# A change to a kernel

A Trainium2 kernel in raw Bass. Each change is traced through the code before it is run; then its result is given, and at the end why.

## The inputs

From the reference program:

~~~python
D_MODEL = 1024
BATCH = 1
SEQ = 512
DEPTH = 1
GRID_W = 64
CTX_LEN = 256
MIX_WIDTH = D_MODEL
HG_WIDTH = MIX_WIDTH // 2
HG_HEADS = 4
HG_KDIM = 128
HG_KEYS = HG_HEADS * HG_KDIM
HG_VDIM = HG_WIDTH // HG_HEADS
SC_WIDTH = MIX_WIDTH - HG_WIDTH
CONV_W = 3
CHUNK = 32
N_EXPERTS = 16
EC_CAPACITY = 2
EXPERT_DFF = 2 * D_MODEL
N_MOD = 6
EPS = 1e-6
IN_COLS = 3 * HG_KEYS + 2 * HG_WIDTH + 3 * SC_WIDTH
D_MIX = D_MODEL
HEAD_DIM = 64
RWKV_HEADS = 6
D_RWKV = RWKV_HEADS * HEAD_DIM
DECAY_LORA = 64
AAA_LORA = 64
GATE_LORA = 128
RWKV_LNX_EPS = 64e-5
MOBA_HEADS = 6
D_MOBA = MOBA_HEADS * HEAD_DIM
MOBA_BLOCK = 256
MOBA_TOPK = 3
MOBA_QCHUNK = 32
GMLP_GROUPS = 4
D_GMLP = GMLP_GROUPS * HEAD_DIM
GMLP_CHUNK = 128
D_FF = ((8 * D_MODEL // 3 + 255) // 256) * 256
NORM_EPS = 1e-6
A_COLS = 3 * D_RWKV + DECAY_LORA + AAA_LORA + GATE_LORA
B_COLS = 3 * D_MOBA
C_COLS = 2 * D_GMLP
D_IN = A_COLS + B_COLS + C_COLS
_first_inputs = second_inputs
_narrow_inputs = second_inputs
def setup_inputs(seed=0):
    out = dict(first_inputs(seed))
    for name, value in second_inputs(seed + 1).items():
        if name != "x":
            out[name + "_2"] = value
    for name, value in third_inputs(seed + 2).items():
        if name != "x":
            out[name + "_3"] = value
    return out
def setup_inputs(seed=0):
    import zlib
    import numpy as np
    out = dict(_drawn_inputs(seed))
    spreads = {}
    factors = {}
    for name, (base, spread) in spreads.items():
        noise = np.random.default_rng([zlib.crc32(name.encode()), seed]).standard_normal(out[name].shape)
        drawn = base * np.exp(spread * noise) if base else spread * noise
        out[name] = jnp.asarray(drawn.astype(out[name].dtype))
    for name, factor in factors.items():
        out[name] = (out[name] * factor).astype(out[name].dtype)
    return out
~~~

## The kernel

This version passes the check below. Parts that the changes do not touch are left out, as marked.

~~~python
from contextlib import ExitStack
import numpy as np
import concourse.bass as bass
from concourse import mybir
F32 = mybir.dt.float32
U32 = mybir.dt.uint32
I32 = mybir.dt.int32
ALU = mybir.AluOpType
ACT = mybir.ActivationFunctionType
AX = mybir.AxisListType
P = 128
D = 1024
# ... lines 13 to 70 left out
EXP_START = CHUNK0["experts"]
EXP_END = EXP_START + EXPERTS * EXP_CHUNKS
EXP_RING = 6
LENT0 = CHUNK0["wout2"] - 1
LENT1 = CHUNK0["wout2"] + 1
def slot_use(g):
    held = lambda slot: EXP_START // RING + (slot < EXP_START % RING)
    if g < EXP_START:
        return g % RING, g // RING + 1
    if g < EXP_END:
        n = g - EXP_START
        if n in LENT_ONCE:
            return LENT_ONCE[n], 1
        m = {4: 3, 6: 4, 7: 5}.get(n, n if n < 3 else n - len(LENT_ONCE))
        if m % EXP_RING < RING:
            return RING + m % EXP_RING, m // EXP_RING + 1
        slot = (EXP_START + m % EXP_RING) % RING
        return slot, held(slot) + m // EXP_RING + 1
    m = g - EXP_END
    slot = (EXP_START + 1 + m) % RING
    last = (EXPERTS * EXP_CHUNKS - len(LENT_ONCE)) // EXP_RING
    return slot, held(slot) + last + (slot == EXP_START % RING) + m // RING + 1
LENT_ONCE = {3: 6, 5: 7}
SCATTERED = (41, 42, 43, 50, 51, 52, 14, 15)
def deep_blocks(k_tiles):
    return [(k, min(4, (k_tiles - k) // 2)) for k in range(0, k_tiles, 8)]
def deep_places(k_tiles):
    places, chunk, at = {}, 0, 0
    for p in range(4):
        for b, (_, n) in enumerate(deep_blocks(k_tiles)):
            if at + 4 * n > WT:
                chunk, at = chunk + 1, 0
            places[p, b] = chunk, at
            at += 4 * n
    return places
VECTORS = [
    ("c2", 16), ("b_ada", 48), ("norm_mix", 8), ("norm_ffn", 8), ("norm_final", 8), ("lb", 16),
    ("hg_norm", 1), ("conv1", 12), ("w_router", 128),
    ("pre_mix", 8), ("mu", 11), ("w0", 3), ("a0", 3), ("k_k", 3), ("k_a", 3), ("r_k", 3),
    ("lnx_g", 3), ("lnx_b", 3), ("ln_g", 2), ("ln_b", 2), ("post_mix", 8), ("pre_ffn", 8),
    ("post_ffn", 8), ("w2a2", 384), ("g2", 384), ("ws", 512), ("bs", 256),
    ("mix_pre3", 8), ("q_norm", 3), ("kv_norm", 2), ("conv3", 248), ("conv_b", 8), ("ln3_g", 8),
    ("ln3_b", 8), ("b_pw2", 8), ("mix_post3", 8), ("mlp_pre3", 8), ("mlp_post3", 8),
]
# ... lines 115 to 120 stand in the diff
def offsets(parts):
    at, out = 0, {}
    for name, n in parts:
        out[name] = (at, n)
        at += n
    return out, at
VOFF, NV = offsets(VECTORS)
COFF, NC = offsets(CONSTANTS)
SILU_DONE, LORA_IN, ROTARY = 1, 2, 3
CONTEXT_KEYS, LOW_RANK = 1, 2
KEY_SUMS, Y_SUMS, CONV_SUM = 0, 3, 6
LEVELS_IN, POSITIONS_IN = 16, 32
class Semaphores:
    def __init__(self, nc, stack):
        self.nc, self.stack, self.known, self.seen = nc, stack, {}, {}
    def __getitem__(self, name):
        if name not in self.known:
            self.known[name] = self.stack.enter_context(self.nc.semaphore(name))
        return self.known[name]
    def next(self, reader, name, step=1):
        self.seen[reader, name] = self.seen.get((reader, name), 0) + step
        return self.seen[reader, name]
def three_blocks(nc, x_in, ctx_in, vec_in, const_in, levels_in, pos_in, w_in, out):
    with ExitStack() as stack:
        S = Semaphores(nc, stack)
        sb = lambda name, shape, dt=F32: stack.enter_context(nc.sbuf_tensor(name, shape, dt))
        ring = sb("ring", [P, RING, WT, P])
        X = sb("X", [P, KD, T])
        H = sb("H", [P, KD, T])
        A = sb("A", [P, ARENA, T])
        vec = sb("vec", [P, NV])
        con = sb("con", [P, NC])
        small = sb("small", [P, 512])
        PS = stack.enter_context(nc.psum_tensor("PS", [P, 8, T], F32))
        def vcol(name, j, n=1):
            return vec[:, VOFF[name][0] + j:VOFF[name][0] + j + n]
        def ccol(name, j=0, n=1):
            return con[:, COFF[name][0] + j:COFF[name][0] + j + n]
        ident, ones, ones64 = ccol("ident", 0, P), ccol("ones", 0, P), ccol("ones64", 0, P)
        eps = ccol("eps", 0)
        mean = ccol("mean", 0, P)
        MOD = small[:, 0:96].rearrange("p (m w) -> p m w", w=2)
        GM = small[:, 96:112].rearrange("p (k w) -> p k w", w=2)
        GF = small[:, 112:120]
        LB, OMLB = small[:, 120:128], small[:, 128:136]
        GAIN12 = small[:, 136:144]
        SILU_C = small[:, 136:152].rearrange("p (k w) -> p k w", w=2)
# ... lines 168 to 218 left out
        def weight_tile(name, n, wide=1):
            g = CHUNK0[name] + n // WT
            if n % WT == 0:
                chunk_loaded(nc.tensor, g)
            v = slot_view(slot_use(g)[0])[:, n % WT:n % WT + wide, :]
            return v.rearrange("p a b -> p (a b)") if wide > 1 else v[:, 0, :]
        def products(name, fs, k_tiles, moving, out_width=T, tile0=0):
            begun = False
            for f in fs:
                bank = open_bank(name, f)
                for k in range(k_tiles):
                    n = tile0 + (f - fs[0]) * k_tiles + k
                    mm = nc.tensor.matmul(bank[:, 0:out_width], weight_tile(name, n), moving(k),
# ... lines 232 to 255 left out
        def first_products(pe, name, raw, sums, norm_at=4):
            base = S.next("pe", "raw", 8) - 8
            banks = [open_bank(name, f) for f in range(4)]
            for k in range(8):
                pe.wait_ge(S["raw"], base + k + 1)
                for f in range(4):
                    mm = nc.tensor.matmul(banks[f], weight_tile(name, 8 * f + k), raw(k), start=k == 0, stop=k == 7)
# ... lines 263 to 270 left out
        def products_as_ready(pe, name, moving, signal):
            banks = [open_bank(name, f) for f in range(4)]
            for k in range(8):
                pe.wait_ge(S[signal], k + 1)
                for f in range(4):
                    mm = nc.tensor.matmul(banks[f], weight_tile(name, 8 * f + k), moving(k), start=k == 0, stop=k == 7)
# ... lines 277 to 288 left out
        def first_products_by_halves(pe, name, raw, mean1):
            base = S.next("pe", "raw", 16) - 16
            banks = [open_bank(name, f) for f in range(4)]
            for h in range(2):
                for k in range(8):
                    pe.wait_ge(S["raw"], base + 8 * h + k + 1)
                    for f in range(4):
                        mm = nc.tensor.matmul(banks[f][:, half_of(h)], weight_tile(name, 8 * f + k),
# ... lines 297 to 306 left out
        half_of = lambda h: slice(TC * h, TC * h + TC)
# ... lines 308 to 314 left out
        def products_by_halves(pe, name, k_tiles, moving, sq, f0=0):
            products(name, range(f0, 7), k_tiles, moving, tile0=f0 * k_tiles)
            for h in range(2):
                for k in range(k_tiles):
                    n = 7 * k_tiles + k
                    mm = nc.tensor.matmul(PS[:, 4 + 3 * h, half_of(h)], weight_tile(name, n), moving(k)[:, half_of(h)],
# ... lines 321 to 326 left out
        def other_products(name, moving, nf):
            rounds = (nf - 4) // (RING * WT // 8)
            f0 = 4 + rounds * (RING * WT // 8)
            if rounds > 1:
                products_loop(name, moving, rounds, f0=4)
                products(name, range(f0, nf), 8, moving, tile0=8 * f0)
            else:
                products(name, range(4, nf), 8, moving, tile0=32)
        def blocks(v):
            return v[:, 0:4], v[:, 4:8], v[:, 8:12], v[:, 12:16]
        FAST, at = {}, 0
# ... lines 338 to 516 left out
        def deep_input(name, b, half, t):
            k0, n = DEEP[name]["blocks"][b]
            return A[:, k0 + half * n:k0 + half * n + n, half_of(t)]
# ... lines 520 to 586 left out
        def deep_dve(dve, name, gain):
# ... lines 588 to 592 left out
            def sums(p, b):
                k0, n = d["blocks"][b]
                q = nb * p + b
                x = lambda half, t: deep_input(name, b, half, t)
# ... lines 597 to 701 left out
        def link(eng, engine, ins):
            ins.then_inc(S[f"{engine}_step"], 1)
            eng.wait_ge(S[f"{engine}_step"], S.next(engine, f"{engine}_step"))
# ... lines 705 to 707 left out
        def norm_sum(pe, sq, n, bank, stat=None):
# ... lines 709 to 712 left out
        def norm_power(act, bank, r, width, eps_col=None, scale=None):
# ... lines 714 to 722 left out
        MROW = lambda n: A[:, 49, n % 4 * P:(n % 4 + 1) * P]
# ... lines 724 to 800 left out
        def first_tensor(pe):
# ... lines 802 to 817 left out
            for n, f in enumerate(ORDER1):
# ... lines 819 to 821 left out
                for k in range(8):
                    if n == 0:
                        pe.wait_ge(S["h_ready"], base + k + 1)
                    w = weight_tile("win1", n * 8 + k)
# ... lines 826 to 839 left out
            def context_tokens(u):
# ... lines 841 to 843 left out
                for tt in range(2):
                    nc.tensor.transpose(PS[:, 4 + u % 2, tt * P:(tt + 1) * P],
                                        CF[:, (4 * d + h) * TC + tt * P:(4 * d + h) * TC + (tt + 1) * P], ident)
                    mm = nc.tensor.transpose(PS[:, 4 + u % 2, (2 + tt) * P:(3 + tt) * P],
                                             CVAL[:, h * TC + tt * P:h * TC + (tt + 1) * P], ident)
# ... lines 849 to 865 left out
            for f in range(3):
                if f == 2:
                    output_turn(HEADS1 - 1)
                for k in (0, 1, 2, 4, 5, 6):
                    if f == k == 0:
                        banks = [open_bank("wout1", 0), open_bank("wout1", 1), open_bank("wout1", 2)]
                    nc.tensor.matmul(banks[f], weight_tile("wout1", 8 * f + k), A[:, k, :], start=k == 0, stop=False)
            pe.wait_ge(S["mixed1"], HEADS1)
            for f in range(3):
                for k in (3, 7):
                    mm = nc.tensor.matmul(banks[f], weight_tile("wout1", 8 * f + k), A[:, k, :], start=False, stop=k == 7)
# ... lines 877 to 885 left out
            def tokens_first(k):
                bank = open_bank("tok1", k)
                for tt in range(TT):
                    mm = nc.tensor.transpose(bank[:, tt * P:(tt + 1) * P], H[:, k, tt * P:(tt + 1) * P], ident)
                mm.then_inc(S["product"], 1)
            for f in range(3, 8):
                products("wout1", [f], 8, lambda k: A[:, k, :], tile0=8 * f)
# ... lines 893 to 912 left out
            for tt in range(TT):
                mm = nc.tensor.transpose(PS[:, 7, tt * EXPERTS:(tt + 1) * EXPERTS], LRAW[:, tt * P:(tt + 1) * P],
                                         ident[0:EXPERTS, 0:EXPERTS])
# ... lines 916 to 919 left out
            for tt in range(TT):
                mm = nc.tensor.transpose(PS[0:EXPERTS, 7, tt * P:(tt + 1) * P], AFF[:, tt, :], ident)
            mm.then_inc(S["routed_pe"], 1)
            for k in range(2, 8):
                tokens_first(k)
            for n in range(20, 24):
                if n == 22:
                    pe.wait_ge(S["mod"], mods(21))
                ada_unit(pe, n, 4 + n % 2, "ada_g", 16 * (n - 20))
                if n % 2:
                    pe.wait_ge(S["ada_rows"], n + 1)
                    ada_turn(pe, n - 1, 4)
                    ada_turn(pe, n, 4, P + 2)
            pe.wait_ge(S["mod"], mods(23))
            pe.wait_ge(S["routed_dve"], 4)
            for tt in range(TT):
                mm = nc.tensor.transpose(PS[:, 7, tt * EXPERTS:(tt + 1) * EXPERTS], PLACED[:, tt * P:(tt + 1) * P],
                                         ident[0:EXPERTS, 0:EXPERTS])
            mm.then_inc(S["routed_pe"], 1)
            all_drained(pe, "tok1", 8)
            pe.wait_ge(S["pick"], 1)
            for k in range(8):
                gather_tile(pe, k, first=k == 0)
            experts_tensor(pe)
            for k in range(8):
                combine_tile(pe, k, EXPERTS // 2, bank=6)
        TF, LF, PR, CU, RE = a(32), a(33), a(34), a(35), a(46)
        TK, KI, KE, OT, KET, OSQ = a(38), a(45), a(47), a(48), a(50), a(51)
        QD = (a(41), a(42))
        ST = (a(36), a(37), a(43), a(44))
        SC = lambda h, d: a(ZF + 4 * d + h)
        VT = lambda h: a(I1 + h)
        CTOK = (a(51), a(52))
        TOTAL = (small[:, 220:236], small[:, 236:252])
        OSUM, ORR = small[:, 192:196], small[:, 196:200]
        by_tile = lambda v: v.rearrange("p (a b) -> p a b", b=P)
        late_dest = lambda i: a(dest1(LATE1[i // 2][i % 2]))
        late_index = lambda f: next(2 * c + pair.index(f) for c, pair in enumerate(LATE1) if f in pair)
        CONV_AT = {2: 0, 3: 1, 5: 2}
        def chunk_at(u, m):
            return m if u % 2 == 0 else NCHUNK1 - 1 - m
        def tile_at(u, g):
            return g if u % 2 == 0 else TT - 1 - g
        def mods(n):
            return n - 6 if n < 16 else 10 if n < 18 else 11 if n < 20 else 12 if n < 22 else 13
# ... lines 965 to 988 stand in the diff
            dve.wait_ge(S["ada_turned"], n0 + units)
            mod = MOD[:, 2 * n0:2 * (n0 + units), :].rearrange("p (n h) w -> p n h w", h=2)
            bias = vcol("b_ada", 2 * n0, 2 * units).rearrange("p (n h) -> p n h", h=2)
            for half in range(2):
                v = nc.vector.tensor_tensor(mod[:, :, half],
                                            PS[:, bank + half, col:col + 2 * units].rearrange("p (n w) -> p n w", w=2),
                                            bias[:, :, half].unsqueeze(2).to_broadcast([P, units, 2]), ALU.add)
            v.then_inc(S["mod"], 1)
        def late_product(pe, c, j, ks):
            for k in ks:
                if k == 0:
                    if c == 0:
                        drained(pe, "win1", 24 + j)
                    elif j == 0:
                        pe.wait_ge(S["mod"], mods(7 + c))
                    else:
                        pe.wait_ge(S["late_out"], 2 * c)
                mm = nc.tensor.matmul(PS[:, j, :], weight_tile("mix1", c * WT + 8 * j + k), H[:, k, :],
                                      start=k == 0, stop=k == 7)
                if j == k == 0:
                    mm.then_inc(S["chunk_used"], 1)
            if k == 7:
                mm.then_inc(S["late"], 1)
        def late_unit(pe, c):
            pe.wait_ge(S["late_out"], 2 * c + 1)
            ada_unit(pe, 8 + c, 0, "mix1", c * WT + 16)
        def late_act(act, c):
            for j in range(2):
                act.wait_ge(S["late"], 2 * c + j + 1)
                func = ACT.Silu if LATE1[c][j] < 20 else ACT.Copy
                nc.scalar.activation(late_dest(2 * c + j), PS[:, j, :], func).then_inc(S["late_out"], 1)
        def linear_attention_tensor(pe):
            pe.wait_ge(S["cstate"], 8)
            def values(h):
                for tt in range(TT):
                    mm = nc.tensor.transpose(PS[:, 7, tt * P:(tt + 1) * P], A[:, I1 + h, tt * P:(tt + 1) * P], ident)
                mm.then_inc(S["head_turn"], 1)
            def output_turn(h):
                pe.wait_ge(S["o_tok"], 2 * h + 2)
                for tt in range(TT):
                    mm = nc.tensor.transpose(PS[:, 7, tt * P:(tt + 1) * P], OT[:, tt * P:(tt + 1) * P], ident)
                mm.then_inc(S["head_turn"], 1)
            def keys(u):
                pe.wait_ge(S["qk"], u + 1)
# ... lines 1033 to 1036 left out
                for tt in range(TT):
                    mm = nc.tensor.transpose(PS[:, 7, tt * P:(tt + 1) * P], KE[:, tt * P:(tt + 1) * P], ident)
                mm.then_inc(S["ke_t"], 1)
            def scores(u):
                pe.wait_ge(S["ctok_out"], 8 + u + 1)
                for tt in range(TT):
                    s = slice(tt * P, (tt + 1) * P)
                    mm = nc.tensor.matmul(PS[:, 7, s], KI[:, s], QD[u % 2][:, s], start=True, stop=True)
                mm.then_inc(S["scores"], 1)
            def keys_values(u):
                if u:
                    pe.wait_ge(S["kv_used"], u)
                for g in range(TT):
                    tt = tile_at(u, g)
                    for c in range(4):
                        rows = slice(CHUNK1 * c, CHUNK1 * (c + 1))
                        mm = nc.tensor.matmul(PS[:, 3 + c, tt * P:(tt + 1) * P], KET[rows, tt * P:(tt + 1) * P],
                                              VT(u // 2)[rows, tt * P:(tt + 1) * P], start=True, stop=True)
                mm.then_inc(S["kv"], 1)
            def within(u):
# ... lines 1057 to 1060 left out
                for tt in range(TT):
                    s = slice(tt * P, (tt + 1) * P)
# ... lines 1063 to 1135 left out
        def output_squares(act, h):
            act.wait_ge(S["o_tok"], 2 * h + 1)
            for tt in range(TT):
                s = slice(tt * P, (tt + 1) * P)
# ... lines 1140 to 1171 left out
        def running_sums_dve(dve, u):
            dve.wait_ge(S["logf"], u + 1)
            link(dve, "dve", nc.vector.tensor_tensor_scan(PR, ccol("reset", 0, T), LF, 0.0, ALU.mult, ALU.add))
# ... lines 1175 to 1194 left out
        def linear_attention_dve(dve):
            def masked_scores(u):
                dve.wait_ge(S["scores"], u + 1)
                mask = ccol("blk_le" if u % 2 == 0 else "blk_ge", 0, P).unsqueeze(1).to_broadcast([P, TT, P])
# ... lines 1199 to 1296 left out
        def gather_tile(pe, k, i=None, i0=0, first=False):
            half = k // 4
            if k % 4 == 0 and i is not None:
                pe.wait_ge(S["comb_out"], i * 8 + (8 * i0 + 7 + half))
            for tt in range(TT):
                mm = nc.tensor.matmul(PS[:, 2 + half, k % 4 * P:(k % 4 + 1) * P], HTOK[:, tt, k * P:(k + 1) * P],
# ... lines 1303 to 1327 left out
        def expert_pair_tensor(pe, i, i0):
            g0 = CHUNK0["experts"] + 2 * EXP_CHUNKS * i0
            for b in range(2):
# ... lines 1331 to 1343 left out
                def turn(c):
                    pe.wait_ge(S["hid"], at(4, c + 3))
                    pe.wait_ge(S["turned_out"], at(4, c + 1))
                    for j in range(4):
                        mm = nc.tensor.matmul(PS[:, 4 + c % 2, j * CAP:(j + 1) * CAP],
                                              HID[:, c, j * P:(j + 1) * P], ident[0:CAP, 0:CAP],
                                              start=True, stop=True)
                    mm.then_inc(S["hid_turned"], 1)
                def down(c):
# ... lines 1353 to 1356 left out
                    for j in range(4):
                        for half in range(2):
                            mm = nc.tensor.matmul(PS[CAP * half:CAP * (half + 1), 6 + half, :], HT[:, 4 * c + j, :],
                                                  expert_tile(slot, 8 * j + 4 * half),
# ... lines 1361 to 1418 left out
        def pick_dve(at):
            slots = ccol("iota", 1, CAP)
# ... lines 1421 to 1431 left out
        def expert_pair_dve(dve, i, i0):
            column = lambda n, w: bass.ds(i * 2 + (2 * i0 + n), w) if i0 else slice(n, n + w)
# ... lines 1434 to 1438 left out
            for b in range(2):
# ... lines 1440 to 1451 left out
                else:
                    dve.wait_ge(S["pair"], i + (i0 + 1))
                    nc.vector.tensor_scalar(PUT, ccol("iota", 0, T), PAIR[:, 0:1], PAIR[:, 1:2], ALU.is_equal, ALU.mult
                                            ).then_inc(S["put"], 1)
                dve.wait_ge(S["chunk_used"], expert_chunks(i, 2 * EXP_CHUNKS * i0 + EXP_CHUNKS * (b + 1)))
                for half in range(2):
                    v = nc.vector.tensor_copy(YS[CAP * b:CAP * (b + 1), half * T:(half + 1) * T],
                                              PS[CAP * half:CAP * (half + 1), 6 + half, :])
                v.then_inc(S["y_out"], 1)
        def first_act(act):
            act.wait_ge(S["c2_in"], 16)
            nc.scalar.activation(SILU_C.rearrange("p a b -> p (a b)"), vcol("c2", 0, 16), ACT.Silu).then_inc(S["act_once"], 1)
# ... lines 1464 to 1467 left out
            act.wait_ge(S["ctx_in"], 16)
            norm_squares(act, lambda k: CX[:, k, :], lambda k: HC[:, k, :], 8)
            norm_power(act, PS[:, 6, 0:TC], RC, D)
            act.wait_ge(S["c_dve"], 1)
            link(act, "act", nc.scalar.activation(LB, LBD, ACT.Sigmoid))
            nc.scalar.activation(OMLB, LB, ACT.Identity, scale=-1.0, bias=ccol("ones", 0)).then_inc(S["c_act"], 1)
            for e, (f, w) in enumerate(WIN1):
                if on_act(f):
                    bank, done = product_ready(act, "win1", e)
                    func = ACT.Copy if f < 4 else ACT.Sigmoid
                    dst = CZ[:, (f - 4) * TC:(f - 3) * TC] if w else a(dest1(f))
                    nc.scalar.activation(dst, bank[:, 0:TC] if w else bank, func).then_inc(done, 1)
                if f == 11 and w:
                    act.wait_ge(S["c_dve"], 2)
                    nc.scalar.activation(CL, CF, ACT.Ln).then_inc(S["c_act"], 1)
                if f == 3:
                    act.wait_ge(S["c_dve"], 3)
                    nc.scalar.activation(CF, CF, ACT.Exp).then_inc(S["c_act"], 1)
            log_act(act, 0)
            decays_act(act, 0)
            late_act(act, 0)
            for u in range(8):
                act.wait_ge(S["ctok"], u + 1)
                if u >= 2:
                    act.wait_ge(S["ckv"], u - 1)
                nc.scalar.activation(CTOK[u % 2], PS[:, 4 + u % 2, :], ACT.Copy).then_inc(S["ctok_out"], 1)
            linear_attention_act(act)
            for k in range(8):
                drained(act, "wout1", k)
                if k >= 3:
                    act.wait_ge(S["sq_sum"], max(1, k - 3))
                nc.scalar.activation(SQ1[k % 3], X[:, k, :], ACT.Square).then_inc(S["sq_tile"], 1)
            act.wait_ge(S["routed_pe"], 2)
            link(act, "act", nc.scalar.activation(RSTD1, PS[:, 5, 64:68], ACT.Ln, bias=eps, scale=1.0 / D))
            nc.scalar.activation(RSTD1, RSTD1, ACT.Exp, scale=-0.5).then_inc(S["rexp"], 1)
            act.wait_ge(S["routed_dve"], 2)
            nc.scalar.activation(AFF, AFF, ACT.Exp).then_inc(S["rexp"], 1)
            act.wait_ge(S["rexp"], 1)
            for k in range(8):
                bank, done = product_ready(act, "tok1", k)
                for tt in range(TT):
                    v = nc.scalar.activation(HTOK[:, tt, k * P:(k + 1) * P], bank[:, tt * P:(tt + 1) * P], ACT.Identity,
                                             scale=RSTD1[:, tt:tt + 1])
                v.then_inc(done, 1)
# ... lines 1512 to 1519 stand in the diff
                    act.wait_ge(S["ada_turned"], n + 1)
                    for m in (n - 1, n):
                        for half in range(2):
                            o = P + 2 * (m % 2)
                            v = nc.scalar.activation(MOD[:, 2 * m + half, :], PS[:, 4 + half, o:o + 2], ACT.Identity,
                                                     bias=vcol("b_ada", 2 * m + half))
                    v.then_inc(S["mod"], 1)
            act.wait_ge(S["gath"], 2)
            gathered_act(act)
            experts_act(act)
        def convolution_dve(dve, k):
            grid = lambda t: t.rearrange("p (r w) -> p r w", w=GRID_W)
            dve.wait_ge(S["late_out"], max(late_index(f + k) for f in (20, 24, 28)) + 1)
            u, y, z = a(GC + k), a(GB + k), a(V1 + k)
            link(dve, "dve", nc.vector.tensor_tensor(u, u, z, ALU.mult))
            link(dve, "dve", nc.vector.tensor_scalar(z, u, vcol("conv1", 4 + k), None, ALU.mult))
            link(dve, "dve", nc.vector.scalar_tensor_tensor(grid(z)[:, :, 1:], grid(u)[:, :, :-1], vcol("conv1", k),
                                                            grid(z)[:, :, 1:], ALU.mult, ALU.add))
            link(dve, "dve", nc.vector.scalar_tensor_tensor(grid(z)[:, :, :-1], grid(u)[:, :, 1:], vcol("conv1", 8 + k),
# ... lines 1539 to 1544 stand in the diff
                    dst, src, r = (H, X, RX) if n == 3 else (HC, CX, RC)
                    dve.wait_ge(S["rstd"], S.next("dve", "rstd"))
                    for k in range(8):
                        v = nc.vector.tensor_tensor(dst[:, k, :], src[:, k, :], r, ALU.mult)
                    link(dve, "dve", v)
            for n in range(6, 8):
                ada_rows_dve(dve, n, n % 2)
            dve.wait_ge(S["c2_in"], 16)
            ada_mod_dve(dve, 0, 8, 2, 0)
            dve.wait_ge(S["mod"], 1)
            for w in range(2):
                v = nc.vector.scalar_tensor_tensor(GM[:, :, w], MOD[:, 8:16, w], 1.0, vcol("norm_mix", 0, 8),
                                                   ALU.add, ALU.mult)
            link(dve, "dve", v)
            for k in range(8):
                for w, dst in enumerate((H, HC)):
                    v = nc.vector.tensor_scalar(dst[:, k, :], dst[:, k, :], GM[:, k, w:w + 1], MOD[:, k, w:w + 1],
                                                ALU.mult, ALU.add)
                v.then_inc(S["h_ready"], 1)
            dve.wait_ge(S["inputs"], 32)
            nc.vector.tensor_tensor(LBD, vcol("lb", 0, 8), vcol("lb", 8, 8), ALU.subtract).then_inc(S["c_dve"], 1)
            for e, (f, w) in enumerate(WIN1):
                if not on_act(f):
                    bank, done = product_ready(dve, "win1", e)
                    dst = CZ[:, (f - 4) * TC:(f - 3) * TC] if w else a(dest1(f))
                    nc.vector.tensor_copy(dst, bank[:, 0:TC] if w else bank).then_inc(done, 1)
            all_drained(dve, "win1", 24)
            dve.wait_ge(S["c_act"], 1)
            c = lambda t, b: t[:, b * TC:(b + 1) * TC]
            for b in range(8):
                v = nc.vector.tensor_scalar(c(CF, b), c(CKEY, b), OMLB[:, b:b + 1], LB[:, b:b + 1], ALU.mult, ALU.add)
            link(dve, "dve", v)
            nc.vector.tensor_scalar(CKEY, CF, -1.0, 1.0, ALU.mult, ALU.add).then_inc(S["c_dve"], 1)
            dve.wait_ge(S["c_act"], 2)
            for b in range(8):
                v = nc.vector.tensor_tensor_scan(c(CF, b), ccol("onerow", 0, TC), c(CL, b), 0.0, ALU.mult, ALU.add)
            link(dve, "dve", v)
            for b in range(8):
                if b < 4:
                    link(dve, "dve", nc.vector.tensor_copy(DUMMYC, c(CF, b)[:, TC - 1:TC]))
                    v = nc.vector.tensor_scalar(c(CF, b), c(CF, b), DUMMYC, -1.0, ALU.subtract, ALU.mult)
                else:
                    v = nc.vector.tensor_tensor(c(CF, b), c(CF, b), c(CL, b), ALU.subtract)
                if b < 7:
# ... lines 1589 to 1606 left out
            nc.vector.tensor_copy(GATES[:, :, 0:1], ccol("tok", 0, TT).unsqueeze(2))
# ... lines 1608 to 1612 left out
            for k in range(8):
# ... lines 1614 to 1620 left out
                if k == 1:
                    dve.wait_ge(S["shift"], 1)
                    link(dve, "dve", nc.vector.tensor_copy(SHIFT_C, PS[0:EXPERTS, 5, 0:1]))
                    nc.vector.tensor_scalar(SHIFT_D, ident[0:EXPERTS, 0:EXPERTS], SHIFT_C, None, ALU.mult
# ... lines 1625 to 1650 left out
            link(dve, "dve", nc.vector.tensor_tensor_scan(PLACED, ccol("onerow", 0, T)[0:EXPERTS, :], TAKEN, 0.0,
# ... lines 1652 to 1779 left out
        def block1_norms_act(act):
# ... lines 1781 to 1789 left out
            nc.scalar.activation(R2, PS[:, 6, :], ACT.Ln, bias=ccol("eps", 3))
# ... lines 1791 to 1826 left out
        def attention_tensor(pe, h0, heads, parts, v_tok, rows):
# ... lines 1828 to 1836 left out
            for h in range(heads):
                for qt in range(TT):
# ... lines 1839 to 1842 left out
                    for kt in range(qt + 1):
                        mm = nc.tensor.transpose(PS[:, 4 + u % 2, kt * P:(kt + 1) * P], PROB[:, qt, kt * P:(kt + 1) * P], ident)
# ... lines 1845 to 1850 left out
                o = PS[rows(h), 6 + h % 2, :]
# ... lines 1852 to 1867 left out
        def att_leave(act, h0, h, bank, dest, rows):
            act.wait_ge(S["att_out"], h0 + h + 1)
            nc.scalar.activation(dest, PS[rows, bank, :], ACT.Copy).then_inc(S["att_heads"], 1)
        def att_max(dve, h0, u, scale, bank):
# ... lines 1872 to 1874 left out
            link(dve, "dve", nc.vector.tensor_tensor(own, own, ccol("future", 0, P), ALU.add))
# ... lines 1876 to 1883 left out
        def attention_act(act, h0, heads, scale, dest, rows):
            units = TT * heads
            for u in range(units):
# ... lines 1887 to 1889 left out
                if u % TT == 2 and u >= TT:
                    h = u // TT - 1
                    att_leave(act, h0, h, 6 + h % 2, dest(h), rows(h))
            att_turned(act, h0, units - 1, 4 + (units - 1) % 2, PT_)
            att_leave(act, h0, heads - 1, 6 + (heads - 1) % 2, dest(heads - 1), rows(heads - 1))
# ... lines 1895 to 1900 left out
        half64 = lambda h: slice(64 * (h % 2), 64 * (h % 2) + 64)
# ... lines 1902 to 1928 left out
        def moba_steps(pe, u0):
            for u in (u0, u0 + 1):
# ... lines 1931 to 1933 left out
                for kt in range(u % TT + 1):
                    mm = nc.tensor.transpose(PS[:, 5 + u % 2, kt * P:(kt + 1) * P], MPROB[u % TT][:, kt * P:(kt + 1) * P], ident)
# ... lines 1936 to 1955 left out
        def low_rank_tensor(p):
            if p == LORA_PAIR:
# ... lines 1958 to 1961 left out
                for f in range(6):
                    bank = open_bank("lora2", f)
                    rows = slice(0, 64) if f < 3 else slice(64, 128)
                    nc.tensor.matmul(bank, vec[rows, VOFF["w2a2"][0] + f % 3 * P:VOFF["w2a2"][0] + (f % 3 + 1) * P],
                                     A[rows, LO, :], start=True, stop=True).then_inc(S["product"], 1)
# ... lines 1967 to 2012 left out
        def second_dve(dve):
# ... lines 2014 to 2035 left out
            nc.vector.tensor_tensor(as_tiles(WS), as_tiles(vcol("ws", 0, 512)),
                                    ccol("le", 0, P).unsqueeze(1).to_broadcast([P, 4, P]), ALU.mult)
# ... lines 2038 to 2090 left out
        def rwkv_tensor(pe):
            def late_query(j):
                for k in range(8):
                    mm = nc.tensor.matmul(PS[:, j, :], weight_tile("win2", 176 + 8 * j + k), H[:, k, :],
# ... lines 2095 to 2104 left out
            for j in range(3):
                for tt in range(TT):
                    mm = nc.tensor.transpose(PS[:, 1 + j, tt * P:(tt + 1) * P], a(MV + j)[:, tt * P:(tt + 1) * P], ident)
# ... lines 2108 to 2111 left out
            for j in range(2):
                for tt in range(TT):
                    mm = nc.tensor.transpose(PS[:, 6 + j, tt * P:(tt + 1) * P], a(MG + j)[:, tt * P:(tt + 1) * P], ident)
# ... lines 2115 to 2125 left out
            def turned(p):
                pe.wait_ge(S["prep"], p + 1)
                for n, src in enumerate((VT2 + p, BI[p], KX[p]), 3 * p):
                    if n >= 2:
                        pe.wait_ge(S["tok"], n - 1)
                    for c in range(4):
                        mm = nc.tensor.transpose(PS[:, 4 + n % 2, c * P:(c + 1) * P], a(src)[:, c * P:(c + 1) * P], ident)
                    mm.then_inc(S["tok_turn"], 1)
            def within(h):
                rows, p = half64(h), h // 2
                for c in range(4):
# ... lines 2137 to 2139 left out
                    s = slice(c * P, (c + 1) * P)
                    rhs = KR[p][rows, c, :, :].rearrange("p q t -> p (q t)")
                    nc.tensor.matmul(PS[:, m % 4, 0:256], a(BI[p])[rows, s], rhs, start=True, stop=True)
                    nc.tensor.matmul(PS[:, m % 4, 256:512], a(KX[p])[rows, s], rhs, start=True, stop=True
# ... lines 2144 to 2156 left out
            for g in range(2):
                for j in range(3):
# ... lines 2159 to 2161 left out
                    for c in range(4):
                        mm = nc.tensor.transpose(PS[:, 3 + q % 5, c * P:(c + 1) * P], SC2[3 * g + j][:, c, 0, :], ident)
                    mm.then_inc(S["xnx"], 1)
                for n in range(1, INV_LEVELS):
# ... lines 2166 to 2171 left out
                    for j in range(3):
                        pe.wait_ge(S["nx_out"], (g * (INV_LEVELS - 1) + n - 1) * 3 + j + 1)
                        for turned in (0, 1) if n < INV_LEVELS - 1 else (1,):
# ... lines 2175 to 2177 left out
                            for c in range(4):
                                t = slice(c * P, (c + 1) * P)
# ... lines 2180 to 2185 left out
            for c in range(4):
                if c:
                    pe.wait_ge(S["state"], c)
                for h in range(6):
                    rows, p, i = half64(h), h // 2, slice(64 * h, 64 * h + 64)
                    o = PS[:, h % 2, p * 64:p * 64 + 64]
                    if c:
                        nc.tensor.matmul(o, KR[p][rows, c, 0, :], STATE[rows, p, :], start=True, stop=False)
# ... lines 2194 to 2197 left out
                for h in range(6):
                    i = slice(64 * h, 64 * h + 64)
# ... lines 2200 to 2203 left out
                if c < 3:
                    for h in range(6):
                        rows, p, i = half64(h), h // 2, slice(64 * h, 64 * h + 64)
                        o = PS[rows, 1, p * 64:p * 64 + 64]
# ... lines 2208 to 2212 left out
                for h in range(6):
                    rows, p, i = half64(h), h // 2, slice(64 * h, 64 * h + 64)
                    o = PS[rows, 2, p * P:(p + 1) * P]
                    if c:
                        nc.tensor.matmul(o, STATE[rows, p, :], KR[p][rows, c, 1, :], start=True, stop=False)
# ... lines 2218 to 2223 left out
            def others(f):
                for k in (6, 7, 3, 4, 5):
                    mm = nc.tensor.matmul(banks[f], weight_tile("wout2", 8 * f + k), a(MIX2[k]), start=k == 6, stop=False)
# ... lines 2227 to 2253 left out
            for p in range(3):
# ... lines 2255 to 2257 left out
                for f in range(3):
                    mm = nc.tensor.matmul(banks[f], weight_tile("wout2", 8 * f + p), a(MIX2[p]), start=False, stop=p == 2)
                    if p == 2:
                        mm.then_inc(S["product"], 1)
        def rwkv_act(act):
# ... lines 2263 to 2275 left out
            for p in range(3):
                nc.scalar.activation(a(KINV[p]), a(KINV[p]), ACT.Exp, scale=-0.5, bias=ccol("eps", 2)).then_inc(S["kk_inv"], 1)
# ... lines 2278 to 2303 left out
            wide_ident = ident.unsqueeze(1).to_broadcast([P, 4, P])
# ... lines 2305 to 2331 left out
            for p in range(3):
                act.wait_ge(S["summed"], S.next("act", "summed"))
                v = nc.scalar.activation(a(34 + p), PS[:, 4 + p, :], ACT.Ln, bias=ccol("eps", 1), scale=1.0 / 64)
# ... lines 2335 to 2349 left out
        def rwkv_dve(dve):
# ... lines 2351 to 2404 left out
            def masked(m0, m1):
                pairs = lambda v: v.rearrange("p (r w) -> p r w", r=2)
                mask = ccol("lt", 0, 2 * P).unsqueeze(1).to_broadcast([P, 2, 2 * P])
# ... lines 2408 to 2483 left out
        full = lambda h: slice(0, P)
        mla_parts = lambda h: [(a(QN + h), a(KN + h)),
                               (A[half64(h), QR + h // 2, :], A[half64(h), KROPE, :])]
        def third_tensor(pe):
            first_products_by_halves(pe, "win3a", RAW, lambda: deep_mean(pe, "ffout2", 1))
            moving = normed_input(pe)
            products("win3a", range(4, 6), 8, moving, tile0=32)
            norm_sum(pe, lambda k: a(24 + k), 3, PS[:, 5, :])
            norm_sum(pe, lambda k: a(27 + k), 2, PS[:, 6, :])
            products("win3a", range(6, 8), 8, moving, tile0=48)
            def swapped(j):
                src = KROPE if j == 0 else QR + j - 1
                nc.tensor.matmul(PS[:, ROPE_BANK[j], :], ccol("swap", 0, P), a(src), start=True, stop=True
# ... lines 2497 to 2499 left out
            products("uqkv3", range(12, 14), 2, lambda k: a(CKV + k), tile0=36)
# ... lines 2501 to 2504 left out
            products("uqkv3", range(14, 20), 2, lambda k: a(CKV + k), tile0=40)
            pe.wait_ge(S["roped"], 1)
            swapped(4)
            for f in range(20, 28):
                half, tt = (f - 20) // TT, (f - 20) % TT
                bank = open_bank("uqkv3", f)
                for k in range(2):
                    n = 52 + 4 * (2 * half + k)
                    mm = nc.tensor.matmul(bank, a(CKV + k)[:, tt * P:(tt + 1) * P], weight_tile("uqkv3", n, 4),
# ... lines 2514 to 2527 left out
            products("win3b", range(26, 28), 8, lambda k: H[:, k, :], tile0=26 * 8)
            norm_sum(pe, lambda k: a(GLU_A + k), 8, PS[:, 5, :])
            products("win3b", range(28, 30), 8, lambda k: H[:, k, :], tile0=28 * 8)
            products_as_ready(pe, "pw3", lambda k: a(GLU_B + k), "conv_act")
            products("pw3", range(4, 8), 8, lambda k: a(GLU_B + k), tile0=32)
# ... lines 2533 to 2587 left out
        def third_uqkv(f):
            if f < 20:
                return a(QN + f if f < 8 else QR + f - 8 if f < 12 else KN + f - 12)
            half, tt = (f - 20) // TT, (f - 20) % TT
            return VTOK3[:, tt, half * T:(half + 1) * T]
        def third_dve(dve):
# ... lines 2594 to 2598 left out
            link(dve, "dve", nc.vector.tensor_scalar(a(ANG), a(ANG), ccol("invf", 0), None, ALU.mult))
# ... lines 2600 to 2613 left out
            link(dve, "dve", nc.vector.tensor_scalar(a(SIN), a(SIN), ccol("sgn", 0), None, ALU.mult))
# ... lines 2615 to 2729 left out
    for (p, b), (chunk, at) in places.items():
# ... lines 2731 to 2739 left out
def weight_stream(i):
# ... lines 2741 to 2753 left out
    half = f.shape[1] // 2
    pairs = np.stack([f[:, :half].reshape(D, NFF2, P), f[:, half:].reshape(D, NFF2, P)], axis=2).reshape(D, -1)
# ... lines 2756 to 2764 left out
    w3b = w3[:, 960:].reshape(D, -1, P)[:, ORDER3].reshape(D, -1)
    out += [chunks(tiles_fk(w)) for w in (i["w_o_attn_3"][0], w3b, i["w_pw2_3"][0], i["w_out_3"][0],
                                          i["w_ff1_3"][0])]
    out += [deep_weights_laid(i["w_ff2_3"][0])]
    return np.concatenate(out, axis=0)
def vectors(i):
    col = {
        "c2": np.stack([columns(i["c"][0]), columns(i["c_ctx"])], axis=2).reshape(P, 16),
        "b_ada": columns(i["b_ada"][0]), "norm_mix": columns(i["norm_mix"][0]),
        "norm_ffn": columns(i["norm_ffn"][0]), "norm_final": columns(i["norm_final"]),
        "lb": columns(i["lb_logits"]), "hg_norm": columns(i["hg_norm"][0]), "conv1": columns(i["conv_w"][0]),
        "w_router": i["w_router"][0].reshape(KD, P, EXPERTS).transpose(1, 0, 2).reshape(P, -1),
        "pre_mix": columns(i["pre_mix_g_2"][0]), "mu": columns(i["rwkv_mu_2"][0]), "w0": columns(i["rwkv_w0_2"][0]),
        "a0": columns(i["rwkv_a0_2"][0]), "k_k": columns(i["rwkv_k_k_2"][0]), "k_a": columns(i["rwkv_k_a_2"][0]),
        "r_k": columns(i["rwkv_r_k_2"][0]), "lnx_g": columns(i["rwkv_lnx_g_2"][0]),
        "lnx_b": columns(i["rwkv_lnx_b_2"][0]), "ln_g": columns(i["gmlp_ln_g_2"][0]),
        "ln_b": columns(i["gmlp_ln_b_2"][0]), "post_mix": columns(i["post_mix_g_2"][0]),
        "pre_ffn": columns(i["pre_ffn_g_2"][0]), "post_ffn": columns(i["post_ffn_g_2"][0]),
        "w2a2": np.concatenate([i["rwkv_w2_2"][0], i["rwkv_a2_2"][0]], axis=0), "g2": i["rwkv_g2_2"][0],
        "ws": i["gmlp_w_s_2"][0].transpose(2, 0, 1).reshape(P, -1),
        "bs": np.repeat(i["gmlp_b_s_2"][0].reshape(2, 2, 1, P), 64, axis=2).transpose(1, 2, 0, 3).reshape(P, -1),
        "mix_pre3": columns(i["norm_mix_pre_3"][0]), "q_norm": columns(i["q_norm_3"][0]),
        "kv_norm": columns(i["kv_norm_3"][0]),
        "conv3": i["conv_w_3"][0, :, 0].reshape(TAPS3, KD, P).transpose(2, 1, 0).reshape(P, -1),
        "conv_b": columns(i["conv_b_3"][0]), "ln3_g": columns(i["conv_ln_g_3"][0]),
        "ln3_b": columns(i["conv_ln_b_3"][0]), "b_pw2": columns(i["b_pw2_3"][0]),
        "mix_post3": columns(i["norm_mix_post_3"][0]), "mlp_pre3": columns(i["norm_mlp_pre_3"][0]),
        "mlp_post3": columns(i["norm_mlp_post_3"][0]),
    }
    for name, n in VECTORS:
        assert col[name].shape == (P, n), name
    return np.ascontiguousarray(np.concatenate([col[name] for name, _ in VECTORS], axis=1))
def constants():
    r = np.arange(P)
    row, colm = r[:, None], r[None, :]
    f = lambda a: np.broadcast_to(a, (P, a.shape[-1])).astype(np.float32)
    level, levelt = [], []
    for n in range(INV_LEVELS):
        b = 1 << n
        m = (row // (2 * b) == colm // (2 * b)) & (row % (2 * b) >= b) & (colm % (2 * b) < b)
        level.append(m)
        levelt.append(m.T)
    swap = row == np.where(colm % 64 < 32, colm + 32, colm - 32)
    j = r % 32
# ... lines 2809 to 2814 stand in the diff
        "iota": f(np.arange(T)[None]), "reset": f((np.arange(T) % CHUNK1 != 0)[None]),
        "tok": f(row + P * np.arange(4)[None]), "own16": f(row == np.arange(16)[None]),
        "vblk": f(row // 32 == np.arange(4)[None]),
        "eps": f(np.array([[1e-6, 64e-5, 20 * np.log(2) / 2, 1e-12]])),
        "invf": (10000.0 ** (-(2 * j.astype(np.float32)) / 64)).astype(np.float32)[:, None],
        "sgn": np.where(r % 64 < 32, -1.0, 1.0).astype(np.float32)[:, None],
        "onerow": f(np.ones((1, T))), "mean": f(np.full((P, P), 1.0 / D)),
    }
    for name, n in CONSTANTS:
        assert c[name].shape == (P, n), name
    c = np.concatenate([c[name] for name, _ in CONSTANTS], axis=1)
    return np.ascontiguousarray(c), f(np.concatenate(level + levelt, axis=1))
def kernel(**inputs):
    import concourse.bacc as _bacc
    from concourse.bass_utils import run_bass_kernel_spmd as _run
    i = {n: np.asarray(a) for n, a in inputs.items()}
    const, levels = constants()
    arrays = {
        "x": i["x"][0].T.reshape(KD, P, T).transpose(1, 0, 2),
        "ctx": i["ctx"][0].T.reshape(KD, P, TC).transpose(1, 0, 2),
        "vec": vectors(i), "const": const, "levels": levels, "pos": i["positions_3"], "weights": weight_stream(i),
    }
    arrays = {f"in_{n}": np.ascontiguousarray(a) for n, a in arrays.items()}
    nc = _bacc.Bacc("TRN2", target_bir_lowering=False, num_devices=1)
    args = [nc.dram_tensor(n, a.shape, mybir.dt.from_np(a.dtype), kind="ExternalInput").ap() for n, a in arrays.items()]
    out = nc.dram_tensor("out_y", (P, KD, T), F32, kind="ExternalOutput").ap()
    three_blocks(nc, *args, out)
    got = _run(nc, [arrays], core_ids=[0]).results[0]["out_y"]
    return np.ascontiguousarray(got.transpose(1, 0, 2).reshape(1, D, T).transpose(0, 2, 1))
~~~

## The check

Each version is built for the chip and then run in the instruction-level simulator with its race detector on. The run must end, and the outputs must be finite and agree with the reference within bounds. A version can fail by a data race, a semaphore race, a deadlock, NaN or inf, wrong values, a read of memory that it has not written, or a refusal by the build. The simulator fills memory that was never written with NaN and refuses most reads of bytes that still belong to an earlier tile.

## Change 1, to the kernel above

~~~diff
--- before.py
+++ after.py
@@ -115,6 +115,7 @@
 CONSTANTS = [
     ("ident", 128), ("ones", 128), ("ones64", 128), ("lt", 128), ("le", 128), ("future", 128),
     ("swap", 128), ("eps", 4), ("invf", 1), ("sgn", 1),
+    ("own2", 2),
     ("blk_le", 128), ("blk_ge", 128), ("iota", 512), ("reset", 512), ("tok", 4), ("own16", 16),
     ("vblk", 4), ("onerow", 512), ("mean", 128),
 ]
@@ -965,24 +966,26 @@
         def ada_unit(pe, n, bank, name, tile0):
             for k in range(8):
                 for half in range(2):
-                    mm = nc.tensor.matmul(PS[64 * half:64 * half + 2, bank, 0:P], SILU_C[:, k, :],
-                                          weight_tile(name, tile0 + 2 * k + half), start=k == 0, stop=k == 7)
+                    at = 64 * half + 32 * (k % 2)
+                    mm = nc.tensor.matmul(PS[at:at + 2, bank, 0:P], SILU_C[:, k, :],
+                                          weight_tile(name, tile0 + 2 * k + half), start=k < 2, stop=k >= 6,
+                                          tile_position=(0, at))
                     if (tile0 + 2 * k + half) % WT == 0:
                         mm.then_inc(S["chunk_used"], 1)
             mm.then_inc(S["ada"], 1)
         def ada_turn(pe, n, bank, col=P):
             pe.wait_ge(S["ada_rows"], n + 1)
             for half in range(2):
-                rows = slice(64 * half, 64 * half + 2)
-                mm = nc.tensor.matmul(PS[:, bank + half, col:col + 2], MROW(n)[rows, :], ident[rows, rows],
+                rows = slice(64 * half, 64 * half + 34)
+                mm = nc.tensor.matmul(PS[:, bank + half, col:col + 2], MROW(n)[rows, :], ccol("own2", 0, 2)[rows, :],
                                       start=True, stop=True)
             mm.then_inc(S["ada_turned"], 1)
         def ada_rows_dve(dve, n, bank):
             dve.wait_ge(S["ada"], n + 1)
             if n >= 4:
                 dve.wait_ge(S["ada_turned"], n - 3)
-            for half in range(2):
-                rows = slice(64 * half, 64 * half + 2)
+            for at in range(0, P, 32):
+                rows = slice(at, at + 2)
                 v = nc.vector.tensor_copy(MROW(n)[rows, :], PS[rows, bank, 0:P])
             v.then_inc(S["ada_rows"], 1)
         def ada_mod_dve(dve, n0, units, bank, col=P):
@@ -1512,8 +1515,8 @@
             for n in range(20, 24):
                 act.wait_ge(S["ada"], n + 1)
                 act.wait_ge(S["ada_turned"], n - 3)
-                for half in range(2):
-                    rows = slice(64 * half, 64 * half + 2)
+                for at in range(0, P, 32):
+                    rows = slice(at, at + 2)
                     v = nc.scalar.activation(MROW(n)[rows, :], PS[rows, 4 + n % 2, 0:P], ACT.Copy)
                 v.then_inc(S["ada_rows"], 1)
                 if n % 2:
@@ -1539,6 +1542,7 @@
                                                             grid(z)[:, :, :-1], ALU.mult, ALU.add))
             nc.vector.tensor_tensor(y, y, z, ALU.mult).then_inc(S["conv1"], 1)
         def first_dve(dve):
+            link(dve, "dve", nc.vector.memset(A[:, 49, :], 0.0))
             for n in range(6):
                 ada_rows_dve(dve, n, n % 2)
                 if n in (3, 5):
@@ -2809,6 +2813,7 @@
     c = {
         "ident": f(row == colm), "ones": f(np.ones((P, P))), "ones64": f(row // 64 == colm // 64),
         "le": f(row <= colm), "lt": f(row < colm),
+        "own2": f(row[:, :2] % 32 == colm[:, :2]),
         "blk_le": f((row // 32 == colm // 32) & (row <= colm)),
         "blk_ge": f((row // 32 == colm // 32) & (row >= colm)),
         "future": f(np.where(colm > row, -1e30, 0.0)), "swap": f(swap),
~~~

### Trace

1. The diff, in order.
 - `CONSTANTS`: `("own2", 2)` goes in after `sgn`; `NC` grows by 2, and offsets from `blk_le` onward move by 2.
 - `ada_unit`: output rows become `at = 64*half + 32*(k%2)`, with `start=k < 2`, `stop=k >= 6` and `tile_position=(0, at)`. It touches `PS[.., bank, 0:128]`, `chunk_used` and `ada`.
 - `ada_turn`: contraction over 34 rows of `MROW(n)` instead of 2, against `own2` instead of `ident`.
 - `ada_rows_dve`: four 2-row copies at 0, 32, 64, 96 instead of two.
 - The ACT loop for n = 20..23: the same four copies from bank `4 + n % 2`.
 - `first_dve`: a linked `memset` of `A[:, 49, :]`.
 - `constants()`: the `own2` array.

2. `own2` shape and value. `row[:, :2]` on a (128,1) array stays (128,1), and `colm[:, :2]` is (1,2). The comparison is (128,2), which meets `assert c[name].shape == (P, n)`. Rows 0, 32, 64, 96 hold (1,0); rows 1, 33, 65, 97 hold (0,1); every other row is (0,0).

3. Do the shifted offsets break a reader? Readers go through `COFF`. The one printed access that spans two constants is `ccol("lt", 0, 2 * P)`, which covers `lt` and `le`. Both stand before the insertion and remain adjacent. `ccol("mean", 0, P)` ends at the new `NC`, and `con` is allocated with that `NC`. The tile grows by 8 bytes per partition. The SBUF total cannot be formed from the printed lines.

4. Is `own2` loaded before its first read? `ada_turn` formerly read `ident`, the first constant; now it reads a column after `sgn`. The lines that load `con`, and the PE's wait for them, are left out. A load split inside `con` would matter here, but none is printed. This remains a small open risk.

5. `ada_unit`, first trips. k=0, half=0: at=0, start. k=0, half=1: at=64, start. k=1: at=32 and at=96, both start. k=2: at=0 and 64, accumulate. k=6 stops the groups at 0 and 64, k=7 those at 32 and 96. So rows 0:2 hold the even-k sum of half 0 and rows 32:34 its odd-k sum; rows 64:66 and 96:98 do the same for half 1. Each group has exactly one start.

6. Can the start at k=1 clear the partial sum of k=0? The Trainium skill's PSUM page says a start clears bits over the bank times the 32-partition quadrants written. M is 2, so each group occupies one quadrant, and the four groups occupy four different quadrants. They are independent even when open together. The sums survive.

7. Is the matmul legal? Stationary `SILU_C[:, k, :]` is 128x2 starting at partition 0, so the row position is 0. The output starts at 0/32/64/96, which equals the column position given. The TensorE page asks for exactly that agreement. The moving width is 128, within a bank. All four use the same full row span, so the different-row-tile PSUM collision does not arise.

8. The signal on the last matmul. `mm.then_inc(S["ada"], 1)` sits on k=7, half=1, at=96. Does it cover the writes at 0, 32 and 64? The TensorE page states that matmuls start and complete in program order, concurrent tiles included. One increment on the last is enough. The `chunk_used` test still uses `tile0 + 2 * k + half`, so its count is unchanged.

9. `ada_rows_dve`. Copies run at 0, 32, 64, 96, and the increment rides on the last. `range(0, P, 32)` gives four trips, so `v` is the copy at 96. The queue is strict FIFO, and `ada_rows` still rises by one per unit, so `pe.wait_ge(S["ada_rows"], n + 1)` is met as before. Each copy has one PSUM input and starts on a quadrant boundary.

10. Reuse of an `MROW` slot. n=4 reuses the slot of n=0 and waits for `ada_turned` ≥ 1, the turn of unit 0. The 34-row read ends before that increment, so the two new rows per half are covered by the same wait. ACT at n=20 waits for `n - 3` = 17, which is the turn of unit 16, the previous holder of slot 0.

11. `ada_turn` contraction. half=0 reads rows 0..33, half=1 reads rows 64..97. Result column w = row w + row 32+w for half 0, and row 64+w + row 96+w for half 1. That is even plus odd sum, equal to the former 8-term sum apart from fp32 rounding order. A row start of 64 with 34 rows fits in a 64-row strip; `within` in the RWKV part already contracts rows 64:128 into 128 output partitions.

12. Rows 2..31 and 66..95 of plane 49 are multiplied by zero, so NaN there would poison the result. Who writes them? `link(dve, "dve", nc.vector.memset(A[:, 49, :], 0.0))` is the first DVE instruction of `first_dve` and covers all four slots and all partitions. The link increments `dve_step` and waits through `S.next`, so the copies for n=0 come after completion. PE reads after `ada_rows`, which follows those copies. The printed plane names (32..38, 41..48, 50..52) skip 49. Any finite leftover would still give zero.

13. Does the memset hit something already loaded? Units 0..3 write plane 49 at n=0..3 while the context and X are being prepared, so the plane was already set aside at that time, at least on rows 0:2 and 64:66. No printed buffer takes its other partitions.

14. New PSUM quadrants 1 and 3 in the unit banks. At n=20..23 the banks are 4 and 5, shared with turn columns 128 to 131. `pe.wait_ge(S["mod"], mods(21))` = 12 precedes n=22, so ACT's full-partition reads of turns 20 and 21 end before bank 4 is written again. `ada_turn(pe, n, 4, P + 2)` runs behind `ada_rows` n+1, hence after ACT's four row copies. A start at n=22 clears bits only, and the turn matmuls are single starts.

15. Late units: bank 0 after `late_out` ≥ 2c+1, when ACT has read all 128 partitions. For c ≥ 1 the product into bank 0 waits for `mod` of unit 7+c, after the row copies of all four quadrants. Other full-partition users of these banks, such as `PS[:, 5, 64:68]`, already overlapped quadrants 0 and 2, so an ordering that served those also covers 1 and 3. The waits before units 0..7 and 16..19 are partly left out.

16. Weighing: the split sums, their quadrants, the joining constant, the zeroed rows and the counts agree. The riskiest new access is the 34-row read of `MROW`, closed by the linked memset before any row copy. What remains is the unseen load of `con` and the builder's view of an explicit tile position. The forecast is that it passes.

Verdict before the run: it passes the check (chance of passing: 80 in 100).

### Result

The version passed the check. It also gave the right result on a Trainium2 chip.

## Why change 1 passed

A near version read memory that it had not written, or went out of bounds:

~~~text
RuntimeError: Attempt to read data for psum tensor PS (id: 1) accessed memory that's partially uninitialized
~~~

From that version to this one:

~~~diff
--- before.py
+++ after.py
@@ -116,4 +116,5 @@
     ("ident", 128), ("ones", 128), ("ones64", 128), ("lt", 128), ("le", 128), ("future", 128),
     ("swap", 128), ("eps", 4), ("invf", 1), ("sgn", 1),
+    ("own2", 2),
     ("blk_le", 128), ("blk_ge", 128), ("iota", 512), ("reset", 512), ("tok", 4), ("own16", 16),
     ("vblk", 4), ("onerow", 512), ("mean", 128),
@@ -976,8 +977,7 @@
             pe.wait_ge(S["ada_rows"], n + 1)
             for half in range(2):
-                for odd in range(2):
-                    rows = slice(64 * half + 32 * odd, 64 * half + 32 * odd + 2)
-                    mm = nc.tensor.matmul(PS[:, bank + half, col:col + 2], MROW(n)[rows, :], ident[rows, rows],
-                                          start=odd == 0, stop=odd == 1, tile_position=(64 * half + 32 * odd, 0))
+                rows = slice(64 * half, 64 * half + 34)
+                mm = nc.tensor.matmul(PS[:, bank + half, col:col + 2], MROW(n)[rows, :], ccol("own2", 0, 2)[rows, :],
+                                      start=True, stop=True)
             mm.then_inc(S["ada_turned"], 1)
         def ada_rows_dve(dve, n, bank):
@@ -985,6 +985,6 @@
             if n >= 4:
                 dve.wait_ge(S["ada_turned"], n - 3)
-            for half in range(2):
-                rows = slice(64 * half, 64 * half + 34)
+            for at in range(0, P, 32):
+                rows = slice(at, at + 2)
                 v = nc.vector.tensor_copy(MROW(n)[rows, :], PS[rows, bank, 0:P])
             v.then_inc(S["ada_rows"], 1)
@@ -1516,6 +1516,6 @@
                 act.wait_ge(S["ada"], n + 1)
                 act.wait_ge(S["ada_turned"], n - 3)
-                for half in range(2):
-                    rows = slice(64 * half, 64 * half + 34)
+                for at in range(0, P, 32):
+                    rows = slice(at, at + 2)
                     v = nc.scalar.activation(MROW(n)[rows, :], PS[rows, 4 + n % 2, 0:P], ACT.Copy)
                 v.then_inc(S["ada_rows"], 1)
@@ -1543,4 +1543,5 @@
             nc.vector.tensor_tensor(y, y, z, ALU.mult).then_inc(S["conv1"], 1)
         def first_dve(dve):
+            link(dve, "dve", nc.vector.memset(A[:, 49, :], 0.0))
             for n in range(6):
                 ada_rows_dve(dve, n, n % 2)
@@ -2813,4 +2814,5 @@
         "ident": f(row == colm), "ones": f(np.ones((P, P))), "ones64": f(row // 64 == colm // 64),
         "le": f(row <= colm), "lt": f(row < colm),
+        "own2": f(row[:, :2] % 32 == colm[:, :2]),
         "blk_le": f((row // 32 == colm // 32) & (row <= colm)),
         "blk_ge": f((row // 32 == colm // 32) & (row >= colm)),
~~~

The split sums leave gaps. A unit's matmuls write only `PS[at:at + 2, bank, 0:P]` with at = 0, 32, 64, 96, so partitions 2 to 31, 34 to 63, 66 to 95 and 98 to 127 of those columns get nothing from them. The joining matmul nevertheless reads 34 rows per half.

The near version carried the gap through PSUM: its copies took `slice(64 * half, 64 * half + 34)` from `PS[rows, bank, 0:P]`, including partitions 2 to 31. The message reports a read of partially uninitialized `PS`. It does not name the instruction; likely it is the first such copy in `ada_rows_dve`. The near version's own turn read two rows at a time and needed none of the gap rows.

The passing version copies with `for at in range(0, P, 32)` and `rows = slice(at, at + 2)`, exactly the rows written, on both DVE and ACT. The 34-row read then falls on SBUF, where `link(dve, "dve", nc.vector.memset(A[:, 49, :], 0.0))` has written every gap row, and `own2` multiplies those rows by zero. The deciding rule is the simulator's, from the message and the check: copies such as these may not read unwritten bytes. The PSUM page's zero region, bank times quadrant written, keeps the four open groups apart.

The trace in hindsight. Step 12 decided it: the gap rows of plane 49 are read by the 34-row contraction and the linked memset writes them first. Step 6 rightly closed the four groups by quadrant. Step 9 recorded the four two-row copies but did not ask what a wider copy would read from PSUM, which is what the near version's run shows. Step 4 (the load of `con`), step 13 (other users of plane 49) and part of step 15 rested on left-out lines. The passing run settles those doubts for this version, and the builder's view of the explicit `tile_position` raised in step 16.

To carry over. When a matmul sum is split over column tiles whose outputs fill only a few partitions each, check that every PSUM copy takes only the written rows, and that any wider later read finds its gap rows written in SBUF, even where they are multiplied by zero.
